# A change to a kernel

A Trainium2 kernel in Tile for eight cores. Each change is traced through the code before it is run; then its result is given, and at the end why.

## The inputs

From the reference program:

~~~python
D_MODEL = 1024
BATCH = 1
SEQ = 1024
DEPTH = 1
PLE_DIM = 256
GRID_W = 64
H_DIFF = 4
DH_DIFF = 64
DV_DIFF = 2 * DH_DIFF
H_NA = 8
DH_NA = 64
WIN_R = 8
WIN_C = 16
N_BUCKETS = 32
MAX_DIST = 128
Q_BLOCK = 128
W_A = H_DIFF * DV_DIFF
W_B = H_NA * DH_NA
D_MIX = W_A + W_B
SPLITS = (
    2 * H_DIFF * DH_DIFF,
    2 * H_DIFF * DH_DIFF,
    W_A,
    W_A,
    W_B,
    W_B,
    W_B,
    W_B,
)
D_IN = sum(SPLITS)
EPS = 1e-6
NEG = -1e30
kernel_name = "hybrid_diffattn_natten_encoder_layer"
_first_inputs = setup_float32
_narrow_inputs = setup_float32
~~~

The reference program's inputs, by name, type and shape, before any split over the cores:

~~~text
x: bfloat16 [1, 1024, 1024]
p: bfloat16 [1, 1, 1024, 256]
norm_g: bfloat16 [1, 1024]
w_in: bfloat16 [1, 1024, 4096]
w_out: bfloat16 [1, 1024, 1024]
q_norm_a: bfloat16 [1, 64]
k_norm_a: bfloat16 [1, 64]
lam_q1: bfloat16 [1, 64]
lam_k1: bfloat16 [1, 64]
lam_q2: bfloat16 [1, 64]
lam_k2: bfloat16 [1, 64]
subln_g: bfloat16 [1, 128]
t5_bias: bfloat16 [32, 4]
q_norm_b: bfloat16 [1, 64]
k_norm_b: bfloat16 [1, 64]
na_rpb: bfloat16 [1, 8, 15, 31]
w_ple_gate: bfloat16 [1, 1024, 1024]
w_ple_proj: bfloat16 [1, 256, 1024]
~~~

## The kernel

This version passes the check below.

~~~python
import ml_dtypes
import numpy as np
import concourse.bass as bass
import concourse.tile as tile
from concourse import mybir
from concourse.libnrt import PhysicalAddress, get_dma_mask_from_physical, logical_to_physical_core_id
from contextlib import ExitStack
F32 = mybir.dt.float32
BF16 = mybir.dt.bfloat16
F16 = mybir.dt.float16
ACT = mybir.ActivationFunctionType
ALU = mybir.AluOpType
GROUPS = [list(range(8))]
EPS = 1e-6
NEG = -1e30
BUCKET_STARTS = [
    (-1023, 15), (-90, 14), (-63, 13), (-45, 12), (-31, 11), (-22, 10), (-15, 9), (-11, 8),
    (-7, 7), (-6, 6), (-5, 5), (-4, 4), (-3, 3), (-2, 2), (-1, 1), (0, 0), (1, 17), (2, 18),
    (3, 19), (4, 20), (5, 21), (6, 22), (7, 23), (8, 24), (12, 25), (16, 26), (23, 27),
    (32, 28), (46, 29), (64, 30), (91, 31),
]
def input_shard_spec():
    return {
        "x": (None, ("core_a", "core_b", "hbm"), None),
        "p": (None, None, ("core_a", "core_b", "hbm"), None),
        "t5_bias": (None, ("core_a", "core_b")),
        "na_rpb": (None, ("core_a", "core_b", "hbm"), None, None),
    }
def _onehot():
    m = np.zeros((32, 2048), np.float32)
    rel = np.arange(2048) - 1024
    rel[0] = -1023
    bucket = np.zeros(2048, np.int64)
    for start, b in BUCKET_STARTS:
        bucket[rel >= start] = b
    m[bucket, np.arange(2048)] = 1.0
    return m
def _na_masks():
    col = np.zeros((128, 2, 40), np.float32)
    row = np.zeros((128, 12), np.float32)
    for ri in range(4):
        for ci in range(32):
            q = ri * 32 + ci
            for half, base in ((0, max(ci - 8, 0)), (1, min(ci, 24))):
                for cj in range(40):
                    if not base <= cj < base + 16:
                        col[q, half, cj] = NEG
            for j in range(12):
                if not 0 <= j - ri < 8:
                    row[q, j] = NEG
    return np.concatenate([col.reshape(128, 80), row], axis=1)
def kernel(tc, ins, outs):
    nc = tc.nc
    out = outs[0]
    x = ins["x"][0]
    w_in = ins["w_in"][0]
    w_out = ins["w_out"][0]
    w_gate = ins["w_ple_gate"][0]
    w_proj = ins["w_ple_proj"][0]
    p_in = ins["p"][0, 0]
    onehot_d = nc.inline_tensor(_onehot().astype(ml_dtypes.bfloat16), name="onehot")
    blk = np.kron(np.eye(2), np.ones((64, 64))).astype(np.float32)
    cst_d = nc.inline_tensor(np.concatenate([np.eye(128), blk, _na_masks()], axis=1).astype(ml_dtypes.bfloat16), name="cst_d")
    pid = nc.partition_id()
    head = pid // 2
    half = pid % 2
    LW = 1984
    l_dram = nc.dram_tensor("l_line", (128, LW), BF16)
    rpb_dram = nc.dram_tensor("rpb_line", (32, 560), BF16)
    with ExitStack() as es:
        cst = es.enter_context(tc.sbuf_pool(name="cst", bufs=1))
        wk = es.enter_context(tc.sbuf_pool(name="wk", bufs=2))
        ps = es.enter_context(tc.psum_pool(name="ps", bufs=2))
        nc.scalar.preload_act_table_set("natural_log_exp_and_others")
        def bank(shape, dt=F32, name="b"):
            return ps.tile(shape, dt, tag="b", bufs=4, name=name)
        def pair(shape, dt=F32, name="a"):
            return ps.tile(shape, dt, tag="a", bufs=2, name=name)
        wv = w_in.rearrange("(c p) n -> p c n", p=128)
        xr = cst.tile([128, 1024], BF16, name="xr")
        nc.sync.dma_start(out=xr[:], in_=x[:, :])
        grow = cst.tile([128, 1024], BF16, name="grow")
        nc.scalar.dma_start(out=grow[:], in_=ins["norm_g"][0:1, :].to_broadcast([128, 1024]))
        consts = cst.tile([128, 348], BF16, name="consts")
        nc.scalar.dma_start(out=consts[:], in_=cst_d[:, :])
        zrow = cst.tile([32, 64], BF16, name="zrow")
        nc.gpsimd.memset(zrow[:], 0.0)
        nc.gpsimd.dma_start(out=rpb_dram[:, 0:32], in_=zrow[:, 0:32])
        nc.gpsimd.dma_start(out=rpb_dram[:, 497:560], in_=zrow[:, 0:63])
        nc.gpsimd.dma_start(out=rpb_dram[:, 32:497], in_=ins["na_rpb"][0].rearrange("h a b -> h (a b)").to_broadcast([32, 465]))
        po = cst.tile([128, 256], BF16, name="po")
        nc.sync.dma_start(out=po[:], in_=p_in[:, :])
        wos = cst.tile([128, 1024], BF16, name="wos")
        wB = cst.tile([128, 8, 256], BF16, name="wB")
        wA = cst.tile([128, 8, 512], BF16, name="wA")
        for dst, src in ((0, 2048), (64, 2560), (128, 3072), (192, 3584)):
            nc.sync.dma_start(out=wB[:, :, dst:dst + 64], in_=wv[:, :, bass.ds(pid * 64 + src, 64)])
        KA, VA, QA, ZA = 0, 128, 256, 384
        onehot_b = cst.tile([32, 2048], BF16, tag="onehot", name="onehot_b")
        nc.gpsimd.dma_start(out=onehot_b[:], in_=onehot_d[:, :])
        t5_t = cst.tile([32, 1], BF16, name="t5_t")
        nc.gpsimd.dma_start(out=t5_t[:], in_=ins["t5_bias"][:, :])
        gvec = cst.tile([128, 4], BF16, name="gvec")
        for t, nm, lo in ((2, "q_norm_b", 0), (2, "k_norm_b", 64), (1, "k_norm_a", 0), (1, "k_norm_a", 64),
                          (0, "q_norm_a", 0), (0, "q_norm_a", 64)):
            nc.gpsimd.dma_start(out=gvec[lo:lo + 64, t:t + 1], in_=ins[nm][0].rearrange("(p o) -> p o", o=1))
        t4 = cst.tile([128, 12, 48], BF16, name="t4")
        for ri in range(4):
            off = 32 + (3 - ri) * 31 + 15 - 8
            rb = rpb_dram[0:1, off:off + 1]
            nc.sync.dma_start(out=t4[32 * ri:32 * ri + 32], in_=bass.AP(rb.tensor, rb.offset, [[559, 32], [31, 12], [1, 48]]))
        ident = consts[:, 0:128]
        blk_b = consts[:, 128:256]
        masks = consts[:, 256:348]
        eps_t = cst.tile([128, 1], F32, name="eps_t")
        nc.vector.memset(eps_t[:], EPS)
        epss_t = cst.tile([128, 1], F32, name="epss_t")
        nc.vector.memset(epss_t[:], EPS * 2.0 ** -80)
        sh_t = cst.tile([128, 1], F32, name="sh_t")
        nc.vector.memset(sh_t[:], float(-40 * np.log(2.0)))
        one_t = cst.tile([128, 1], F32, name="one_t")
        nc.vector.memset(one_t[:], 1.0)
        zero_t = cst.tile([128, 1], F32, name="zero_t")
        nc.vector.memset(zero_t[:], 0.0)
        ones_b = cst.tile([128, 640], BF16, name="ones_b")
        nc.vector.memset(ones_b[:], 1.0)
        qb = cst.tile([128, 1024], F16, name="qb")
        kb = cst.tile([128, 1024], F16, name="kb")
        ka = cst.tile([128, 2, 512], F16, name="ka")
        va = cst.tile([128, 8, 128], BF16, name="va")
        q1 = cst.tile([128, 512], F16, name="q1")
        q2 = cst.tile([128, 512], F16, name="q2")
        nc.vector.memset(qb[64:128, :], 0.0)
        nc.vector.memset(kb[64:128, :], 0.0)
        nc.vector.memset(q1[64:128, :], 0.0)
        nc.vector.memset(q2[0:64, :], 0.0)
        prn = [[cst.tile([128, 360 if t in (0, 3) else 480], BF16, name="prn%d%d" % (t, c)) for c in range(2)] for t in range(4)]
        for c in range(2):
            nc.gpsimd.memset(prn[0][c][:, 320:360], 0.0)
            nc.gpsimd.memset(prn[1][c][:, 440:480], 0.0)
            nc.gpsimd.memset(prn[2][c][:, 440:480], 0.0)
            nc.gpsimd.memset(prn[3][c][:, 0:40], 0.0)
        es.enter_context(tc.manual_schedule(engines={mybir.EngineType.PE, mybir.EngineType.Activation, mybir.EngineType.DVE, mybir.EngineType.Pool, mybir.EngineType.SP}))
        identh = cst.tile([128, 128], F16, name="identh")
        nc.vector.tensor_copy(identh[:], ident)
        xTab = cst.tile([128, 2, 8, 4, 128], F16, tag="xT", name="xTab")
        xTa, xTb = xTab[:, 0], xTab[:, 1]
        rstd = cst.tile([128, 1], F32, name="rstd")
        sqx = wk.tile([128, 1024], BF16, tag="prd0", name="sqx")
        nc.scalar.activation(sqx[:], xr[:], ACT.Square, bias=zero_t[:], accum_out=rstd[:])
        xg = wk.tile([128, 1024], F32, tag="nsd", name="xg")
        nc.vector.tensor_tensor(xg[:], xr[:], grow[:], ALU.mult)
        nc.scalar.activation(rstd[:], rstd[:], ACT.Ln, bias=eps_t[:], scale=1.0 / 1024)
        nc.scalar.activation(rstd[:], rstd[:], ACT.Exp, bias=zero_t[:], scale=-0.5)
        xs = [cst.tile([128, 512], F16, name="xs%d" % h) for h in range(2)]
        xn = [cst.tile([128, 4, 128], F16, name="xn%d" % h) for h in range(2)]
        nc.vector.tensor_scalar(xs[0][:], xg[:, 0:512], rstd[:, 0:1], None, ALU.mult)
        nc.scalar.activation(xs[1][:], xg[:, 512:1024], ACT.Copy, scale=rstd[:, 0:1])
        for h in range(2):
            pt = bank([128, 4, 128], F16, name="pt")
            for c in range(4):
                nc.tensor.transpose(pt[:, c, :], xs[h][:, 128 * c:128 * (c + 1)], identh[:])
            if h:
                nc.scalar.copy(xn[h][:], pt[:])
            else:
                nc.vector.tensor_copy(xn[h][:], pt[:])
        with tc.collective(replica_groups=GROUPS, shared_outs=[xTa, xTb], sems=2) as cc:
            ia = cc.remote_dma_broadcast_einops(xTa.rearrange("p r c t -> p r (c t)"), xn[0][:].rearrange("p c t -> p (c t)"), remote_sem=cc.sems[0], repeat="R p f -> S p R f")
            ib = cc.remote_dma_broadcast_einops(xTb.rearrange("p r c t -> p r (c t)"), xn[1][:].rearrange("p c t -> p (c t)"), remote_sem=cc.sems[1], repeat="R p f -> S p R f")
            cc.wait_inc(cc.sems[0], ia, acquire=[xTa])
            cc.wait_inc(cc.sems[1], ib, acquire=[xTb])
        for dst, src in ((KA, 512), (QA, 0), (VA, 1024), (ZA, 1536)):
            nc.gpsimd.dma_start(out=wA[:, :, dst:dst + 128], in_=wv[:, :, bass.ds(head * 128 + src, 128)])
        gsub = cst.tile([128, 1], BF16, name="gsub")
        nc.gpsimd.dma_start(out=gsub[:], in_=ins["subln_g"][0].rearrange("(p o) -> p o", o=1))
        lam_in = cst.tile([128, 4, 64], BF16, name="lam_in")
        for j, nm in enumerate(("lam_q1", "lam_k1", "lam_q2", "lam_k2")):
            nc.gpsimd.dma_start(out=lam_in[:, j, :], in_=ins[nm][0:1, :].to_broadcast([128, 64]))
        kv_block = tc.collective(replica_groups=GROUPS, shared_outs=[ka[:, 1, :], va[64:128]], sems=1, alternate_barrier_sems=True)
        kv = kv_block.__enter__()
        t5_b = cst.tile([32, 128], BF16, name="t5_b")
        nc.vector.tensor_copy(t5_b[:], t5_t[:].to_broadcast([32, 128]))
        lrow = cst.tile([128, 2048], BF16, tag="lrow", name="lrow")
        for j in range(4):
            lps = bank([128, 512], name="lps")
            nc.tensor.matmul(lps[:], lhsT=t5_b[:], rhs=onehot_b[:, 512 * j:512 * (j + 1)], start=True, stop=True)
            if j % 2:
                nc.scalar.copy(lrow[:, 512 * j:512 * (j + 1)], lps[:])
            else:
                nc.vector.tensor_copy(lrow[:, 512 * j:512 * (j + 1)], lps[:])
        woT = cst.tile([128, 8, 128], BF16, name="woT")
        xrT = cst.tile([128, 8, 128], BF16, name="xrT")
        pT = cst.tile([128, 2, 128], BF16, name="pT")
        def transposed(dst, src, n):
            tp = bank([128, n, 128], BF16, name="tp")
            for c in range(n):
                nc.tensor.transpose(tp[:, c, :], src[:, 128 * c:128 * (c + 1)], ident)
            nc.vector.tensor_copy(dst[:], tp[:])
        transposed(xrT, xr, 8)
        transposed(pT, po, 2)
        warm = bank([128, 512], name="warm")
        for _ in range(3):
            nc.tensor.matmul(warm[:], lhsT=ones_b[:, 0:128], rhs=ones_b[:, 128:640], start=True, stop=True)
        nc.sync.dma_start(out=l_dram[:, :], in_=lrow[:, bass.ds(64 - 64 * half, LW)])
        strip_n = cst.tile([128, 1792], BF16, tag="onehot", name="strip_n")
        strip = cst.tile([128, 1792], BF16, name="strip")
        for lo, off in ((0, 192), (64, 64 * LW + 64)):
            base = l_dram[0:1, 0:1]
            nc.sync.dma_start(out=strip_n[lo:lo + 64], in_=bass.AP(base.tensor, base.offset + off, [[LW - 1, 64], [1, 1792]]))
        nc.sync.dma_start(out=wos[:], in_=w_out[bass.ds(pid * 128, 128), :])
        wg = cst.tile([128, 8, 1024], BF16, tag="wg", name="wg")
        nc.sync.dma_start(out=wg[:], in_=w_gate.rearrange("(c p) n -> p c n", p=128))
        wp = cst.tile([128, 2, 1024], BF16, name="wp")
        wo = cst.tile([128, 8, 1024], BF16, name="wo")
        bias_na = cst.tile([128, 2, 2, 12, 40], BF16, name="bias_na")
        for c in range(2):
            o = 8 if c == 0 else 0
            nc.vector.tensor_tensor(bias_na[:, c, 0], t4[:, :, o:o + 40],
                                    masks[:, 40 * c:40 * c + 40].unsqueeze(1).to_broadcast([128, 12, 40]), ALU.add)
            nc.vector.tensor_tensor(bias_na[:, c, 1], bias_na[:, c, 0],
                                    masks[:, 80:92].unsqueeze(2).to_broadcast([128, 12, 40]), ALU.add)
        gs = cst.tile([128, 4], F32, name="gs")
        nc.vector.tensor_scalar(gs[:, 0:1], gvec[:, 0:1], 0.125, None, ALU.mult)
        nc.vector.tensor_copy(gs[:, 1:2], gvec[:, 1:2])
        nc.vector.tensor_scalar(gs[0:64, 2:3], gvec[0:64, 2:3], 0.125, None, ALU.mult)
        nc.vector.tensor_copy(gs[64:128, 2:3], gvec[64:128, 2:3])
        gqa8, gkaf, gqb8 = gs[:, 0:1], gs[:, 1:2], gs[:, 2:3]
        gsub8 = cst.tile([128, 1], F32, name="gsub8")
        def xTc(c):
            return (xTa if c < 4 else xTb), c % 4
        def xhalf(c, sh):
            t, cc_ = xTc(c)
            return t[:, 4 * sh:4 * sh + 4, cc_, :]
        def xown(c):
            t, cc_ = xTc(c)
            return t[:, :, cc_, bass.ds(half * 64, 64)]
        def acc(pp, w, col, rhs_of, cs):
            for c in cs:
                nc.tensor.matmul(pp, lhsT=w[:, c, col:col + 128], rhs=rhs_of(c), start=(c == 0), stop=(c == 7))
        vz = cst.tile([128, 1024], BF16, name="vz")
        zbs = cst.tile([64, 1024], BF16, name="zbs")
        zas = cst.tile([128, 512], F32, name="zas")
        vbn = cst.tile([128, 8, 2, 64], BF16, name="vbn")
        vst = cst.tile([64, 8, 2, 120], BF16, name="vst")
        vg = vz[0:64].rearrange("d (r c) -> d r c", c=64)
        CH = (0, 3, 6, 9, 4, 7, 10, 13)
        pq = [bank([128, 512], name="pq") for _ in range(2)]
        pv_ = [bank([128, 512], name="pv_") for _ in range(2)]
        HI, LO = range(0, 4), range(4, 8)
        for sh in range(2):
            acc(pq[sh][:], wB, 0, lambda c: xhalf(c, sh), HI)
        for sh in range(2):
            acc(pv_[sh][:], wB, 128, lambda c: xhalf(c, sh), HI)
        spb = [pair([128, 512], name="spb") for _ in range(2)]
        sqs = [wk.tile([128, 512], BF16, tag="sqn", name="sqn") for _ in range(2)]
        for sh in range(2):
            acc(pq[sh][:], wB, 0, lambda c: xhalf(c, sh), LO)
            nc.scalar.activation(sqs[sh][:], pq[sh][:], ACT.Square, bias=zero_t[:])
        for sh in range(2):
            acc(pv_[sh][:], wB, 128, lambda c: xhalf(c, sh), LO)
            nc.tensor.matmul(spb[sh][:], lhsT=blk_b, rhs=sqs[sh][:], start=True, stop=True)
            nc.vector.tensor_copy(vz[:, 512 * sh:512 * (sh + 1)], pv_[sh][:])
        def rsqrt(src, scale=1.0 / 64):
            rs = wk.tile([128, 512], F32, tag="rsn", name="rsn")
            nc.scalar.activation(rs[:], src, ACT.Ln, bias=eps_t[:], scale=scale)
            nc.scalar.activation(rs[:], rs[:], ACT.Exp, bias=zero_t[:], scale=-0.5)
            return rs
        def scaled(dst, pp, gv, rs, lo, hi, f=lambda a: a):
            nc.vector.scalar_tensor_tensor(dst, f(pp[lo:hi]), gv[lo:hi], f(rs[lo:hi]), ALU.mult, ALU.mult)
        for sh in range(2):
            rs = rsqrt(spb[sh][:])
            for c in range(2):
                dst = qb[0:64].rearrange("d (t c r w) -> d t c r w", t=4, c=2, r=4)[:, 2 * sh:2 * sh + 2, c]
                scaled(dst, pq[sh], gqb8, rs, 0, 64, lambda a: a.rearrange("d (t r c w) -> d t r c w", t=2, c=2, r=4)[:, :, :, c])
            scaled(kb[0:64, 512 * sh:512 * (sh + 1)], pq[sh], gqb8, rs, 64, 128)
        for k, r in enumerate(CH):
            for c in range(2):
                nc.gpsimd.tensor_copy(vst[:, k, c].rearrange("d (r c) -> d r c", c=40), vg[:, r:r + 3, 24 * c:24 * c + 40])
        yb = cst.tile([64, 1024], BF16, name="yb")
        kg = kb[:].rearrange("d (r c) -> d r c", c=64)
        ROWS = ((0, 8, 4, 0, (0, 1, 2), 0), (0, 11, 0, 1, (0, 1, 2, 3), 0),
                (4, 15, 0, 1, (4, 5, 6, 7), 0), (8, 16, 0, 0, (5, 6, 7), 40))
        N = [{} for _ in range(4)]
        def na_scores(t):
            lo, hi, jr, kind, chunks, lead = ROWS[t]
            nk = (hi - lo) * 40
            sp = pair([128, 2, 512], name="sna")
            N[t]["sp"] = sp
            for c in range(2):
                nc.tensor.matmul(sp[:, c, 0:nk].rearrange("q (r c) -> q r c", c=40),
                                 lhsT=qb[:, 256 * t + 128 * c:256 * t + 128 * c + 128],
                                 rhs=kg[:, lo:hi, 24 * c:24 * c + 40], start=True, stop=True)
        def na_soft(t):
            lo, hi, jr, kind, chunks, lead = ROWS[t]
            nr = hi - lo
            nk = nr * 40
            l = wk.tile([128, 2], F32, tag="lna", name="lna")
            for c in range(2):
                ns = wk.tile([128, 440], F32, tag="nsna", name="nsna")
                mx = wk.tile([128, 1], F32, tag="mxna", name="mxna")
                nc.vector.tensor_tensor_reduce(out=ns[:, 0:nk], in0=N[t]["sp"][:, c, 0:nk],
                                               in1=bias_na[:, c, kind, jr:jr + nr, :].rearrange("q r c -> q (r c)"),
                                               scale=-1.0, scalar=3e38, op0=ALU.add, op1=ALU.min, accum_out=mx[:])
                nc.scalar.activation(prn[t][c][:, lead:lead + nk], ns[:, 0:nk], ACT.Exp, bias=mx[:], scale=-1.0, accum_out=l[:, c:c + 1])
            N[t]["l"] = l
        def na_diag(t):
            rl = wk.tile([128, 2], F32, tag="rlna", name="rlna")
            nc.vector.reciprocal(rl[:], N[t]["l"][:])
            dg = wk.tile([128, 2, 128], BF16, tag="dgna", name="dgna")
            for c in range(2):
                nc.gpsimd.tensor_scalar(dg[:, c, :], ident, rl[:, c:c + 1], None, ALU.mult)
            N[t]["dg"] = dg
        def na_flip(t):
            nch = len(ROWS[t][4])
            pts = wk.tile([128, 2, 4, 128], BF16, tag="ptsna", name="ptsna")
            for c in range(2):
                ptp = bank([128, 4, 128], name="ptna")
                for j in range(nch):
                    nc.tensor.matmul(ptp[0:120, j, :], lhsT=prn[t][c][:, 120 * j:120 * j + 120], rhs=N[t]["dg"][:, c, :], start=True, stop=True)
                if c:
                    nc.scalar.copy(pts[0:120, c, 0:nch, :], ptp[0:120, 0:nch, :])
                else:
                    nc.vector.tensor_copy(pts[0:120, c, 0:nch, :], ptp[0:120, 0:nch, :])
            N[t]["pts"] = pts
        def na_av(t):
            chunks = ROWS[t][4]
            if t % 2 == 0:
                N[0]["op"] = bank([64, 2, 2, 128], name="ona")
            op = N[0]["op"]
            for c in range(2):
                for j, k in enumerate(chunks):
                    nc.tensor.matmul(op[:, c, t % 2, :], lhsT=vbn[0:120, k, c, :], rhs=N[t]["pts"][0:120, c, j, :], start=(j == 0), stop=(j == len(chunks) - 1))
        def na_out(t):
            for c in range(2):
                yv = yb[:].rearrange("d (r c) -> d r c", c=64)[:, 4 * t:4 * t + 8, 32 * c:32 * c + 32]
                zv = zbs[:].rearrange("d (r c) -> d r c", c=64)[:, 4 * t:4 * t + 8, 32 * c:32 * c + 32]
                nc.vector.tensor_tensor(yv, N[0]["op"][:, c].rearrange("d t (r c) -> d (t r) c", c=32), zv, ALU.mult)
        def b_values(g):
            pvt = bank([128, 4, 2, 64], BF16, name="pvt")
            for j in range(4):
                for c in range(2):
                    nc.tensor.transpose(pvt[0:120, j, c, :], vst[:, 4 * g + j, c], ident[0:64, 0:64])
            nc.vector.tensor_copy(vbn[0:120, 4 * g:4 * g + 4], pvt[0:120])
        def silu(dst, src, lo, hi, n, dt):
            zc = wk.tile([128, n], dt, tag="zc", name="zc")
            (nc.gpsimd if dt == BF16 else nc.vector).tensor_scalar(zc[lo:hi], src, -60.0, None, ALU.max)
            e = wk.tile([128, n], F32, tag="nsd", name="se")
            nc.scalar.activation(e[lo:hi], zc[lo:hi], ACT.Exp, bias=zero_t[lo:hi], scale=-1.0)
            nc.scalar.activation(e[lo:hi], e[lo:hi], ACT.Ln, bias=one_t[lo:hi])
            nc.scalar.activation(e[lo:hi], e[lo:hi], ACT.Exp, bias=zero_t[lo:hi], scale=-1.0)
            nc.gpsimd.tensor_tensor(dst, zc[lo:hi], e[lo:hi], ALU.mult)
        VP = {}
        def va_mm():
            VP["p"] = bank([128, 512], name="pv")
            acc(VP["p"][:], wA, VA, xown, range(8))
        def va_mid():
            VP["t"] = wk.tile([128, 512], BF16, tag="at", name="vaT")
            nc.scalar.copy(VP["t"][:], VP["p"][:])
        def va_flip():
            VP["f"] = bank([64, 8, 128], BF16, name="pvf")
            for j in range(8):
                nc.tensor.transpose(VP["f"][:, j, :], VP["t"][:, 64 * j:64 * (j + 1)], ident)
        def va_out():
            nc.scalar.copy(va[0:64], VP["f"][:])
        K = {}
        def ka_mm():
            K["p"] = bank([128, 512], name="pka")
            acc(K["p"][:], wA, KA, xown, range(8))
        def ka_sq():
            K["sq"] = wk.tile([128, 512], BF16, tag="sqn", name="sqk")
            nc.scalar.activation(K["sq"][:], K["p"][:], ACT.Square, bias=zero_t[:])
        def ka_sum():
            K["sp"] = bank([128, 512], name="spk")
            nc.tensor.matmul(K["sp"][:], lhsT=blk_b, rhs=K["sq"][:], start=True, stop=True)
        def ka_rs():
            K["rs"] = rsqrt(K["sp"][:])
        def ka_out():
            scaled(ka[:, 0, :], K["p"], gkaf, K["rs"], 0, 128)
        def strip_order():
            sn = strip_n[:].rearrange("p (m x) -> p m x", x=128)
            so = strip[:].rearrange("p (m x) -> p m x", x=128)
            nc.gpsimd.tensor_copy(so[:, :, 0:64], sn[:, :, bass.ds(64 * half, 64)])
            nc.gpsimd.tensor_copy(so[:, :, 64:128], sn[:, :, bass.ds(64 - 64 * half, 64)])
        def send_kv():
            for arm in tc.SwitchCoreId([mybir.EngineType.Pool], n=128):
                src = arm.pa.phys
                dst = logical_to_physical_core_id(arm.logical ^ 1)
                pa = PhysicalAddress.from_phys(dst)
                mask = get_dma_mask_from_physical(src, dst)
                for o_, i_ in ((ka[:, 1, :], ka[:, 0, :]), (va[64:128], va[0:64])):
                    kv.remote_dma(o_, i_, remote_sem=kv.sems[0], pid=pa.pnc, routing_id=pa.rid, dma_engine_mask=mask)
                inc = 2 * bin(get_dma_mask_from_physical(dst, src)).count("1")
                kv.wait_inc(kv.sems[0], inc, acquire=[ka[:, 1, :], va[64:128]])
            kv_block.__exit__(None, None, None)
            nc.gpsimd.dma_start(out=wp[:], in_=w_proj.rearrange("(c p) n -> p c n", p=128))
            nc.gpsimd.dma_start(out=wo[:], in_=w_out.rearrange("(c p) n -> p c n", p=128))
        def qa_mm():
            K["q"] = bank([128, 512], name="pqa")
            acc(K["q"][:], wA, QA, xown, range(8))
        def qa_sq():
            K["qsq"] = wk.tile([128, 512], BF16, tag="sqn", name="sqq")
            nc.scalar.activation(K["qsq"][:], K["q"][:], ACT.Square, bias=zero_t[:])
        def qa_sum():
            K["qs"] = bank([128, 512], name="spq")
            nc.tensor.matmul(K["qs"][:], lhsT=blk_b, rhs=K["qsq"][:], start=True, stop=True)
        def qa_rs():
            K["qr"] = rsqrt(K["qs"][:])
        def qa_out():
            scaled(q1[0:64], K["q"], gqa8, K["qr"], 0, 64)
            scaled(q2[64:128], K["q"], gqa8, K["qr"], 64, 128)
        def za_mm():
            K["z"] = bank([128, 512], name="pza")
            acc(K["z"][:], wA, ZA, xown, range(8))
        def za_silu():
            silu(zas[:], K["z"][:], 0, 128, 512, F32)
        def zb_silu():
            silu(zbs[:], vz[64:128, :], 64, 128, 1024, BF16)
        rbc = cst.tile([128, 4, 128], BF16, name="rbc")
        rb_ = cst.tile([64, 8, 128], BF16, name="rb_")
        def send_yb():
            with tc.collective(replica_groups=GROUPS, shared_outs=[rb_[:]], sems=1) as cc:
                i2 = cc.remote_dma_broadcast_einops(rb_[:], yb[:].rearrange("d (s f) -> d s f", s=8), remote_sem=cc.sems[0], rearrange="R p S f -> S p R f")
                cc.wait_inc(cc.sems[0], i2, acquire=[rb_[:]])
            rv = rb_[:].rearrange("d (h e) f -> d h e f", e=2)
            nc.sync.dma_start(out=rbc[0:64], in_=rv[:, :, 0])
            nc.sync.dma_start(out=rbc[64:128], in_=rv[:, :, 1])
        neglam = cst.tile([128, 1], F32, name="neglam")
        def lam_all():
            nc.vector.tensor_scalar(gsub8[:], gsub[:], 0.8, None, ALU.mult)
            lp = cst.tile([128, 2], F32, name="lp")
            for j in range(2):
                scr = wk.tile([128, 64], F32, tag="lamscr", name="lamscr")
                nc.vector.tensor_tensor_reduce(out=scr[:], in0=lam_in[:, 2 * j, :], in1=lam_in[:, 2 * j + 1, :], scale=1.0, scalar=0.0,
                                               op0=ALU.mult, op1=ALU.add, accum_out=lp[:, j:j + 1])
            le = cst.tile([128, 2], F32, name="le")
            nc.scalar.activation(le[:], lp[:], ACT.Exp, bias=zero_t[:])
            nc.vector.tensor_sub(neglam[:], le[:, 1:2], le[:, 0:1])
            nc.vector.tensor_scalar(neglam[:], neglam[:], 0.2, None, ALU.subtract)
            nc.vector.tensor_scalar(neglam[:], neglam[:], 2.0 ** 96, -2.0 ** 96, ALU.min, ALU.max)
        ya = cst.tile([128, 512], BF16, name="ya")
        D = [{} for _ in range(4)]
        def d_qk(i, m):
            D[i]["sp", m] = pair([128, 1024], name="sd")
            for j in range(2):
                nc.tensor.matmul(D[i]["sp", m][:, 512 * j:512 * (j + 1)], lhsT=(q1, q2)[m][:, 128 * i:128 * (i + 1)], rhs=ka[:].rearrange("p s (m j) -> p m s j", j=64)[:, 4 * j:4 * j + 4], start=True, stop=True)
        def d_max(i, m):
            d = D[i]
            if m == 0:
                d["l"] = wk.tile([128, 2], F32, tag="ld", name="ld")
                d["pr"] = [None, None]
            d["ns", m] = wk.tile([128, 1024], F32, tag="nsd", name="nsd")
            d["mx", m] = wk.tile([128, 1], F32, tag="mxd", name="mxd")
            nc.vector.tensor_tensor_reduce(out=d["ns", m][:], in0=d["sp", m][:], in1=strip[:, 768 - 256 * i:1792 - 256 * i],
                                           scale=-1.0, scalar=3e38, op0=ALU.add, op1=ALU.min, accum_out=d["mx", m][:])
        def d_exp(i, m):
            d = D[i]
            pr = wk.tile([128, 1024], BF16, tag="prd%d" % m, name="prd")
            nc.scalar.activation(pr[:], d["ns", m][:], ACT.Exp, bias=d["mx", m][:], scale=-1.0, accum_out=d["l"][:, m:m + 1])
            d["pr"][m] = pr
        def d_diag(i):
            d = D[i]
            rl = wk.tile([128, 2], F32, tag="rld", name="rld")
            nc.vector.reciprocal(rl[:], d["l"][:])
            d["dg"] = []
            for m in range(2):
                dg = wk.tile([128, 128], BF16, tag="dgd%d" % m, name="dgd")
                if m:
                    nc.gpsimd.tensor_scalar(dg[:], ident, rl[:, m:m + 1], neglam[:, 0:1], ALU.mult, ALU.mult)
                else:
                    nc.gpsimd.tensor_scalar(dg[:], ident, rl[:, m:m + 1], None, ALU.mult)
                d["dg"].append(dg)
            d["at"] = wk.tile([128, 8, 128], BF16, tag="at", name="at")
        def d_flip(i, g):
            d = D[i]
            d["pt", g] = bank([128, 4, 128], name="ptd")
            for j in range(4):
                kc = 4 * g + j
                for m in range(2):
                    nc.tensor.matmul(d["pt", g][:, j, :], lhsT=d["pr"][m][:, 128 * kc:128 * (kc + 1)], rhs=d["dg"][m][:], start=(m == 0), stop=(m == 1))
        def d_ev(i, g, eng):
            d = D[i]
            if eng:
                nc.vector.tensor_copy(d["at"][:, 4 * g:4 * g + 4, :], d["pt", g][:])
            else:
                nc.scalar.copy(d["at"][:, 4 * g:4 * g + 4, :], d["pt", g][:])
        O = {}
        def d_av(i):
            if i % 2 == 0:
                O["o", i // 2] = bank([128, 512], name="o")
            for kc in range(8):
                nc.tensor.matmul(O["o", i // 2][:, 128 * (i % 2):128 * (i % 2) + 128], lhsT=va[:, kc, :], rhs=D[i]["at"][:, kc, :], start=(kc == 0), stop=(kc == 7))
        def d_sq(h):
            O["sq", h] = wk.tile([128, 256], BF16, tag="sqs", name="sqs")
            nc.scalar.activation(O["sq", h][:], O["o", h][:, 0:256], ACT.Square, bias=zero_t[:], scale=2.0 ** -40)
        def d_norm(h):
            sl = slice(256 * h, 256 * (h + 1))
            o, sp = O["o", h][:, 0:256], O["o", h][:, 256:512]
            nc.tensor.matmul(sp, lhsT=ones_b[:, 0:128], rhs=O["sq", h][:], start=True, stop=True)
            rs = wk.tile([128, 256], F32, tag="rss", name="rss")
            nc.scalar.activation(rs[:], sp, ACT.Ln, bias=epss_t[:], scale=1.0 / 128)
            nc.scalar.activation(rs[:], rs[:], ACT.Exp, bias=sh_t[:], scale=-0.5)
            zm = wk.tile([128, 256], F32, tag="zm", name="zm")
            nc.vector.scalar_tensor_tensor(zm[:], sp, 2.0 ** 48, zas[:, sl], ALU.is_lt, ALU.mult)
            nc.vector.scalar_tensor_tensor(zm[:], o, gsub8[:, 0:1], zm[:], ALU.mult, ALU.mult)
            nc.vector.tensor_tensor(ya[:, sl], zm[:], rs[:], ALU.mult)
        wogs = cst.tile([128, 1024], BF16, name="wogs")
        wog = cst.tile([128, 8, 1024], BF16, tag="xT", name="wog")
        SL = (slice(0, 512), slice(512, 1024))
        def side_wog(n):
            pw = bank([128, 512], name="pw")
            for c in range(8):
                nc.tensor.matmul(pw[:], lhsT=woT[:, c, :], rhs=wg[:, c, SL[n]], start=(c == 0), stop=(c == 7))
            if n:
                nc.scalar.copy(wogs[:, SL[n]], pw[:])
            else:
                nc.vector.tensor_copy(wogs[:, SL[n]], pw[:])
        gx = cst.tile([128, 1024], BF16, name="gx")
        def side_gx(n):
            px = bank([128, 512], name="px")
            for c in range(8):
                nc.tensor.matmul(px[:], lhsT=xrT[:, c, :], rhs=wg[:, c, SL[n]], start=(c == 0), stop=(c == 7))
            if n:
                nc.scalar.copy(gx[:, SL[n]], px[:])
            else:
                nc.vector.tensor_copy(gx[:, SL[n]], px[:])
        def send_wog():
            with tc.collective(replica_groups=GROUPS, shared_outs=[wog[:]], sems=1) as cc:
                inc = cc.remote_dma_broadcast_einops(wog[:], wogs[:], remote_sem=cc.sems[0], repeat="R p f -> S p R f")
                cc.wait_inc(cc.sems[0], inc, acquire=[wog[:]])
        strip_order()
        ka_mm()
        ka_sq()
        na_scores(0)
        va_mm()
        ka_sum()
        ka_rs()
        va_mid()
        na_soft(0)
        na_scores(1)
        ka_out()
        va_flip()
        qa_mm()
        va_out()
        send_kv()
        na_diag(0)
        na_soft(1)
        na_scores(2)
        qa_sq()
        b_values(0)
        na_flip(0)
        qa_sum()
        qa_rs()
        za_mm()
        na_diag(1)
        na_soft(2)
        qa_out()
        na_scores(3)
        na_flip(1)
        b_values(1)
        zb_silu()
        na_soft(3)
        na_av(0)
        na_av(1)
        na_diag(2)
        d_qk(0, 0)
        d_qk(0, 1)
        na_flip(2)
        d_max(0, 0)
        d_exp(0, 0)
        na_diag(3)
        na_out(0)
        lam_all()
        d_qk(1, 0)
        na_flip(3)
        d_max(0, 1)
        d_exp(0, 1)
        na_av(2)
        na_av(3)
        d_qk(1, 1)
        na_out(2)
        transposed(woT, wos, 8)
        za_silu()
        send_yb()
        for i in range(4):
            if i < 3:
                d_max(i + 1, 0)
                d_exp(i + 1, 0)
            d_diag(i)
            if i < 2:
                d_qk(i + 2, 0)
            if i < 3:
                d_max(i + 1, 1)
            if i == 0:
                side_wog(0)
            if i == 1:
                side_wog(1)
                send_wog()
            if i >= 1 and i < 3:
                side_gx(i - 1)
            d_flip(i, 0)
            d_ev(i, 0, 0)
            d_flip(i, 1)
            d_ev(i, 1, 1)
            if i < 2:
                d_qk(i + 2, 1)
            if i < 3:
                d_exp(i + 1, 1)
            if i == 2:
                d_norm(0)
            d_av(i)
            if i == 1:
                d_sq(0)
        pj = [bank([128, 512], name="pj%d" % n) for n in range(2)]
        for n in range(2):
            for c in range(2):
                nc.tensor.matmul(pj[n][:], lhsT=pT[:, c, :], rhs=wp[:, c, SL[n]], start=(c == 0), stop=(c == 1))
        d_sq(1)
        d_norm(1)
        pg = pair([128, 2, 512], name="pg")
        pout = pair([128, 2, 512], name="pout")
        for n in range(2):
            nc.tensor.matmul(pout[:, n, :], lhsT=ident, rhs=xr[:, SL[n]], start=True, stop=False)
            for h in range(4):
                nc.tensor.matmul(pout[:, n, :], lhsT=rbc[:, h, :], rhs=wo[:, 4 + h, SL[n]], start=False, stop=False)
            nc.tensor.matmul(pg[:, n, :], lhsT=ident, rhs=gx[:, SL[n]], start=True, stop=False)
            for h in range(4):
                nc.tensor.matmul(pg[:, n, :], lhsT=rbc[:, h, :], rhs=wog[:, 4 + h, SL[n]], start=False, stop=False)
        ra = cst.tile([128, 8, 64], BF16, name="ra")
        with tc.collective(replica_groups=GROUPS, shared_outs=[ra[:]], sems=1) as cc:
            i1 = cc.remote_dma_broadcast_einops(ra[:], ya[:].rearrange("p (s f) -> p s f", s=8), remote_sem=cc.sems[0], rearrange="R p S f -> S p R f")
            cc.wait_inc(cc.sems[0], i1, acquire=[ra[:]])
        every_t = cst.tile([128, 2, 8, 512], BF16, tag="wg", name="every")
        every = [every_t[:, n] for n in range(2)]
        ots = [cst.tile([128, 512], BF16, name="ot%d" % n) for n in range(2)]
        for n in range(2):
            for h in range(4):
                nc.tensor.matmul(pg[:, n, :], lhsT=ra[:, 2 * h:2 * h + 2, :], rhs=wog[:, h, SL[n]], start=False, stop=(h == 3))
            for h in range(4):
                nc.tensor.matmul(pout[:, n, :], lhsT=ra[:, 2 * h:2 * h + 2, :], rhs=wo[:, h, SL[n]], start=False, stop=(h == 3))
            e = wk.tile([128, 512], F32, tag="rsn", name="e")
            nc.scalar.activation(e[:], pg[:, n, :], ACT.Sigmoid, bias=zero_t[:])
            nc.vector.tensor_tensor(e[:], e[:], pj[n][:], ALU.mult)
            nc.vector.tensor_tensor(ots[n][:], e[:], pout[:, n, :], ALU.add)
        ov = out[0].rearrange("(r p) f -> p r f", r=8)
        with tc.collective(replica_groups=GROUPS, shared_outs=[every[0], every[1]], sems=2) as cc:
            for arm in tc.SwitchCoreId([mybir.EngineType.Pool, mybir.EngineType.SP], n=128):
                rank = arm.logical % 8
                src = arm.pa.phys
                dst = logical_to_physical_core_id(arm.logical - rank)
                pa = PhysicalAddress.from_phys(dst)
                mask = get_dma_mask_from_physical(src, dst)
                for n in range(2):
                    cc.remote_dma(every[n][:, rank, :], ots[n][:], remote_sem=cc.sems[n], pid=pa.pnc, routing_id=pa.rid, dma_engine_mask=mask)
                if rank == 0:
                    total = sum(bin(get_dma_mask_from_physical(logical_to_physical_core_id(arm.logical + r), src)).count("1") for r in range(8))
                    for n in range(2):
                        cc.wait_inc(cc.sems[n], total, acquire=[every[n]])
                    for n in range(2):
                        nc.sync.dma_start(out=ov[:, :, SL[n]], in_=every[n])
~~~

## The check

Each version is built for the chip and then run in the instruction-level simulator with its race detector on. The run must end, and the outputs must be finite and agree with the reference within bounds. A version can fail by a data race, a semaphore race, a deadlock, NaN or inf, wrong values, a read of memory that it has not written, or a refusal by the build. The simulator fills memory that was never written with NaN and refuses most reads of bytes that still belong to an earlier tile. Tile gives a tile its slot at its first write; tiles of one tag take their slots in the order in which the code first writes them, while other ready work may be reordered; a deadlock over slots is found when the kernel is built.

## Change 1, to the kernel above

~~~diff
--- before.py
+++ after.py
@@ -308,7 +308,7 @@
             nc.vector.reciprocal(rl[:], N[t]["l"][:])
             dg = wk.tile([128, 2, 128], BF16, tag="dgna", name="dgna")
             for c in range(2):
-                nc.gpsimd.tensor_scalar(dg[:, c, :], ident, rl[:, c:c + 1], None, ALU.mult)
+                nc.vector.tensor_scalar(dg[:, c, :], ident, rl[:, c:c + 1], None, ALU.mult)
             N[t]["dg"] = dg
         def na_flip(t):
             nch = len(ROWS[t][4])
@@ -325,8 +325,8 @@
         def na_av(t):
             chunks = ROWS[t][4]
             if t % 2 == 0:
-                N[0]["op"] = bank([64, 2, 2, 128], name="ona")
-            op = N[0]["op"]
+                N[t]["op"] = bank([64, 2, 2, 128], name="ona")
+            op = N[t - t % 2]["op"]
             for c in range(2):
                 for j, k in enumerate(chunks):
                     nc.tensor.matmul(op[:, c, t % 2, :], lhsT=vbn[0:120, k, c, :], rhs=N[t]["pts"][0:120, c, j, :], start=(j == 0), stop=(j == len(chunks) - 1))
@@ -334,7 +334,7 @@
             for c in range(2):
                 yv = yb[:].rearrange("d (r c) -> d r c", c=64)[:, 4 * t:4 * t + 8, 32 * c:32 * c + 32]
                 zv = zbs[:].rearrange("d (r c) -> d r c", c=64)[:, 4 * t:4 * t + 8, 32 * c:32 * c + 32]
-                nc.vector.tensor_tensor(yv, N[0]["op"][:, c].rearrange("d t (r c) -> d (t r) c", c=32), zv, ALU.mult)
+                nc.vector.tensor_tensor(yv, N[t]["op"][:, c].rearrange("d t (r c) -> d (t r) c", c=32), zv, ALU.mult)
         def b_values(g):
             pvt = bank([128, 4, 2, 64], BF16, name="pvt")
             for j in range(4):
@@ -465,9 +465,9 @@
             for m in range(2):
                 dg = wk.tile([128, 128], BF16, tag="dgd%d" % m, name="dgd")
                 if m:
-                    nc.gpsimd.tensor_scalar(dg[:], ident, rl[:, m:m + 1], neglam[:, 0:1], ALU.mult, ALU.mult)
+                    nc.vector.tensor_scalar(dg[:], ident, rl[:, m:m + 1], neglam[:, 0:1], ALU.mult, ALU.mult)
                 else:
-                    nc.gpsimd.tensor_scalar(dg[:], ident, rl[:, m:m + 1], None, ALU.mult)
+                    nc.vector.tensor_scalar(dg[:], ident, rl[:, m:m + 1], None, ALU.mult)
                 d["dg"].append(dg)
             d["at"] = wk.tile([128, 8, 128], BF16, tag="at", name="at")
         def d_flip(i, g):
@@ -534,53 +534,53 @@
         va_mm()
         ka_sum()
         ka_rs()
+        na_scores(1)
         va_mid()
         na_soft(0)
-        na_scores(1)
         ka_out()
         va_flip()
         qa_mm()
         va_out()
         send_kv()
+        na_soft(1)
         na_diag(0)
-        na_soft(1)
         na_scores(2)
         qa_sq()
         b_values(0)
         na_flip(0)
+        na_diag(1)
         qa_sum()
         qa_rs()
-        za_mm()
-        na_diag(1)
         na_soft(2)
-        qa_out()
         na_scores(3)
         na_flip(1)
+        qa_out()
+        za_mm()
         b_values(1)
+        na_av(0)
+        na_soft(3)
+        na_diag(2)
+        na_av(1)
+        d_qk(0, 0)
         zb_silu()
-        na_soft(3)
-        na_av(0)
-        na_av(1)
-        na_diag(2)
-        d_qk(0, 0)
-        d_qk(0, 1)
         na_flip(2)
         d_max(0, 0)
+        na_diag(3)
+        d_qk(0, 1)
         d_exp(0, 0)
-        na_diag(3)
-        na_out(0)
+        na_av(2)
+        na_flip(3)
         lam_all()
-        d_qk(1, 0)
-        na_flip(3)
         d_max(0, 1)
         d_exp(0, 1)
-        na_av(2)
+        d_qk(1, 0)
+        na_out(0)
+        za_silu()
         na_av(3)
         d_qk(1, 1)
         na_out(2)
+        send_yb()
         transposed(woT, wos, 8)
-        za_silu()
-        send_yb()
         for i in range(4):
             if i < 3:
                 d_max(i + 1, 0)
@@ -590,13 +590,6 @@
                 d_qk(i + 2, 0)
             if i < 3:
                 d_max(i + 1, 1)
-            if i == 0:
-                side_wog(0)
-            if i == 1:
-                side_wog(1)
-                send_wog()
-            if i >= 1 and i < 3:
-                side_gx(i - 1)
             d_flip(i, 0)
             d_ev(i, 0, 0)
             d_flip(i, 1)
@@ -605,6 +598,12 @@
                 d_qk(i + 2, 1)
             if i < 3:
                 d_exp(i + 1, 1)
+            if i == 0:
+                side_wog(0)
+                side_wog(1)
+                send_wog()
+            if i == 1 or i == 2:
+                side_gx(i - 1)
             if i == 2:
                 d_norm(0)
             d_av(i)
~~~

### Trace

1. Hunks in order.
- `na_diag`: the `dg` writes (tag `dgna`, bufs 2) go from `nc.gpsimd` to `nc.vector`.
- `na_av`/`na_out`: the key of the `ona` bank (tag `b`, 4 slots) becomes `N[t]` for even t, so two `ona` tiles can be live together.
- `d_diag`: `dg` for m=0 and m=1 moves to `nc.vector` (tags `dgd0`, `dgd1`).
- Main order: `na_scores(1)` earlier; `na_diag(0)` after `na_soft(1)`; `na_diag(1)` before `qa_sum`; `qa_out` and `za_mm` after `na_flip(1)`; `na_av` calls spread out; `zb_silu` after `d_qk(0, 0)`; `na_out(0)` after `na_av(2)`; `za_silu` before `na_av(3)`; `transposed(woT...)` after `send_yb`. Among the tags touched: `a`, `b`, `ptsna`, `lna`, `dgna`, `nsd`, `zc`.
- Loop: `side_wog(0)`, `side_wog(1)`, `send_wog` move to the end of trip 0, and `side_gx` to the end of trips 1 and 2.

2. Are the vector operands legal? `dg[:, c, :]` is bf16 in SBUF, `ident` is bf16 in SBUF, and the slices of `rl` and `neglam` used as scalars are `F32` `[128, 1]`. The Trainium skill's page on VectorE requires two pointer scalars of one instruction to share a dtype; both are fp32. Every operand starts at partition 0, so no operands lie in different quadrants. Legal, with the same arithmetic.

3. Does each `ona` key exist before it is read? `na_av(0)` writes `N[0]["op"]`; `na_av(1)` reads `N[1 - 1]`. `na_av(2)` writes `N[2]["op"]`; `na_av(3)` reads `N[3 - 1]`. `na_out` is called with 0 and 2 only. All names resolve.

4. Could splitting `na_av(0)` and `na_av(1)` lose partial sums in the shared bank? The tile is 2*2*128*4 = 2048 bytes per partition, one bank. Each (t, c) group runs from `start=(j == 0)` to its last j before the next starts. By the skill's page on PSUM, a start clears bits, not data, so closed groups keep their results. Between the calls PE writes only `d_qk`'s pair tile; between `na_av(2)` and `na_av(3)` it writes `ptp` and pair tiles. No group is left open.

5. Do four `b` slots suffice in the new order? Live tiles at each allocation:
- `ka_mm` p, `va_mm` p, `ka_sum` sp: 3. `ka_rs`, `va_mid` and `ka_out` free them. `va_flip` f and `qa_mm` q: 2; `va_out` frees f.
- `b_values(0)` q+1; `na_flip(0)` q+2; `qa_sum` q+qs; `qa_rs` frees qs; `na_flip(1)` q+2; `qa_out` frees q.
- `za_mm` z: 1. `b_values(1)`: 2. `na_av(0)` z+ona0: 2. `na_flip(2)`: 4, then both copies free them. `na_av(2)` z+ona0+ona2: 3.
- `na_flip(3)`: the first `ptp` is the fourth. The second needs a release, and the `nc.vector.tensor_copy(pts...` for c=0 stands ahead of it in code. That copy waits only for its matmuls and for the `ptsna` slot.

So a single free slot is enough. `na_out(0)` then frees ona0, `za_silu` frees z and `na_out(2)` frees ona2.

6. Can VectorE reach that c=0 copy? Ahead of it stand `d_max(0, 0)`, which needs `d_qk(0, 0)`, and `na_diag(3)`, which needs `na_soft(3)`; both producers are earlier. `na_out(0)`, which needs `zbs`, is behind the copy. On ScalarE the flip(2) copy follows `zb_silu`, whose Pool clamp follows `send_kv`; that send needs `ka_out` and `va_out`, both earlier. There is no cycle.

7. Pair tag `a`, two slots. `na_scores(1)` now precedes `na_soft(0)`: sna0 and sna1 take the slots of the two `spb` tiles, freed by the earlier `rsqrt` calls. `na_scores(2)` follows `na_soft(0)`. `na_scores(3)` follows `na_soft(1)`. `d_qk(0, 0)` follows `na_soft(2)` and `d_qk(0, 1)` follows `na_soft(3)`. `d_qk(1, 0)` follows `d_max(0, 0)`, and `d_qk(1, 1)` follows `d_max(0, 1)`. Two live at most.

8. SBUF tags with two slots.
- `ptsna`: flip(2) needs pts0 freed, and `na_av(0)` is earlier; flip(3) needs pts1, and `na_av(1)` is earlier. This is where splitting `na_av` could have deadlocked; the order holds.
- `lna`: `na_soft(2)` needs l0, freed by `na_diag(0)`; `na_soft(3)` needs l1, freed by `na_diag(1)`.
- `dgna`: diag(2) follows flip(0), diag(3) follows flip(1).
- `nsd`: zb's `se`, ns(0,0), ns(0,1), za's `se`, ns(1,0), ns(1,1). Za's `se` follows `d_exp(0, 0)`; ns(1,0) follows `d_exp(0, 1)`; ns(1,1) waits for za's Pool multiply, which precedes `send_yb` on Pool. `zc` has only its two silu users.

9. Producers before readers. `zbs` is written by `zb_silu` before `na_out(0)`. `neglam` comes from `lam_all` before `d_diag(0)`. `vbn` groups 4 to 7 come from `b_values(1)` before `na_av(2)`. `q1`/`q2` come from `qa_out`, and `strip` from the first Pool call, before `d_max(0, 0)`. `yb` is complete at `na_out(2)`, ahead of `send_yb`. `woT` precedes the loop and so `side_wog(0)`. `wogs` has both halves before `send_wog`.

10. Does the earlier `send_wog` let a peer overwrite live `xT` bytes? `wog` reuses tag `xT` (16384 bytes both). The last `xTab` reader is `za_mm`, now after `qa_out` but still far ahead. `shared_outs=[wog[:]]` is the declaration under which the passing code already reused this slot. The collectives remain in the order x, kv, yb, wog, ra, final, and every wait keeps its count. The Pool diagonals that left the stretch between `send_yb` and the `ra` exchange carried no cross-core wait. The builder's barrier internals are not printed.

11. The loop's banks. Trip 0: two `ptd`, two `pw`, then `o`; each earlier tile is evacuated before the fifth is needed. Trip 1: o + two `ptd` + `px`: 4. Trip 2 is the same until `d_norm(0)` frees o0 before `d_av(2)` takes o1. Trip 3 and after: o1 + two `ptd`, then o1 + two `pj`. ScalarE's `side_wog(1)` copy follows `d_exp(1, 1)`, which waits only for `d_max(1, 1)`. Nothing points forward.

12. No fault was found. The riskiest place is the second live `ona` bank beside `K["z"]`, leaving `na_flip(3)` one slot; its c=0 vector copy, ahead of `na_out(0)`, closes that. What remains is the unprinted collective barrier under closer spacing. The forecast is a pass.

Verdict before the run: it passes the check (chance of passing: 88 in 100).

### Result

The version passed the check.

## Why change 1 passed

A near version read memory that it had not written, or went out of bounds:

~~~text
concourse.bass_interp.WorkerFailure: Worker process crashed during simulation: 1 (exit code 1), 2 (exit code 1), 3 (exit code 1), 4 (exit code 1), 5 (exit code 1), 6 (exit code 1), 7 (exit code 1), 8 (exit code 1)
Worker 1 raised RuntimeError: Attempt to read data for psum tensor ona_994 (id: 38) accessed memory that's potentially conflicting with
- ona_928 (line 76, id: 33)
(The other workers' errors are in this exception's `raised`, and on stderr.)
~~~

From that version to this one:

~~~diff
--- before.py
+++ after.py
@@ -326,6 +326,6 @@
             chunks = ROWS[t][4]
             if t % 2 == 0:
-                N[0]["op"] = bank([64, 2, 2, 128], name="ona")
-            op = N[0]["op"]
+                N[t]["op"] = bank([64, 2, 2, 128], name="ona")
+            op = N[t - t % 2]["op"]
             for c in range(2):
                 for j, k in enumerate(chunks):
@@ -335,5 +335,5 @@
                 yv = yb[:].rearrange("d (r c) -> d r c", c=64)[:, 4 * t:4 * t + 8, 32 * c:32 * c + 32]
                 zv = zbs[:].rearrange("d (r c) -> d r c", c=64)[:, 4 * t:4 * t + 8, 32 * c:32 * c + 32]
-                nc.vector.tensor_tensor(yv, N[0]["op"][:, c].rearrange("d t (r c) -> d (t r) c", c=32), zv, ALU.mult)
+                nc.vector.tensor_tensor(yv, N[t]["op"][:, c].rearrange("d t (r c) -> d (t r) c", c=32), zv, ALU.mult)
         def b_values(g):
             pvt = bank([128, 4, 2, 64], BF16, name="pvt")
~~~

The easiest place to break was the new order `na_av(2)`, `na_flip(3)`, ..., `na_out(0)`, `na_av(3)`. `na_av(2)` allocates a second `ona` tile before the first has been read. In the near version every name is `N[0]["op"]`, so `na_av(2)` rebinds it. `na_out(0)` then reads the second tile, of which only the `t % 2` = 0 half has been written; the other half is written later by `na_av(3)`. The first tile had no reader left, so its slot could be handed out after `na_av(1)`.

The message fits: a read of `ona_994` touched memory conflicting with `ona_928`. `na_av` makes only two `ona` tiles, and in the near version both `na_out` calls read the second, so `ona_994` is the second and `ona_928` the first: the second had taken the first's slot, and its unwritten half still belonged to the first.

Here `N[t]["op"] = bank(...)`, `op = N[t - t % 2]["op"]` and `N[t]["op"][:, c]` in `na_out` keep the two tiles apart. `na_out(0)` reads the tile that `na_av(0)` and `na_av(1)` filled, and that read keeps its slot. The rule, from the code: a shared name denotes the tile bound last when the reader is traced. The kernel before the change also used `N[0]["op"]`, but called `na_out(0)` before `na_av(2)`.

The trace in hindsight. The forecast was right. Step 3 decided it: even-t keys, with `na_out` called for 0 and 2 only. It tested that the names resolve, but did not say what rebinding `N[0]["op"]` under the new order would do; step 12 instead ranked the free slot at `na_flip(3)` as the risk.

Step 4 is false in "Between the calls PE writes only `d_qk`'s pair tile": between `na_av(0)` and `na_av(1)` stand only `na_soft(3)` and `na_diag(2)`, so PE writes nothing there; `d_qk(0, 0)` follows `na_av(1)`. Its conclusion stands.

Step 10 left the unprinted barrier internals open; the pass settles that doubt for the simulator only, and the chip was not run.

To carry over. When a reorder moves an allocation of a tile kept in a dictionary ahead of the read of the previous one, check which tile each key names at that read, and that all bytes read were written under that tile.
